# A change to a kernel

A Trainium2 kernel in raw Bass. Each change is traced through the code before it is run; then its result is given, and at the end why.

## The inputs

From the reference program:

~~~python
D_MODEL = 1024
BATCH = 1
SEQ = 256
DEPTH = 2
N_EVEN = (DEPTH + 1) // 2
N_ODD = DEPTH // 2
EPS = 1e-6
GDN_HEADS = D_MODEL // 256
GDN_DK = 128
GDN_DV = 128
GDN_CONV = 4
GDN_CHUNK = 64
SB_HEADS = D_MODEL // 128
SB_DH = 64
SB_BLOCK = 128
RET_HEADS = D_MODEL // 256
RET_DK = 256
RET_DV = 512
RET_CHUNK = 128
ROPE_BASE = 10000.0
FFN_HIDDEN = ((8 * D_MODEL // 3 + 255) // 256) * 256
GDN_QK = GDN_HEADS * GDN_DK
GDN_VW = GDN_HEADS * GDN_DV
SB_W = SB_HEADS * SB_DH
HYB_SPLITS = (GDN_QK, GDN_QK, GDN_VW, GDN_VW, GDN_HEADS, GDN_HEADS, SB_W, SB_W, SB_W)
HYB_IN = sum(HYB_SPLITS)
CONV_CH = 2 * GDN_QK + GDN_VW
MIX_W = GDN_VW + SB_W
RET_QK = RET_HEADS * RET_DK
RET_VW = RET_HEADS * RET_DV
RET_SPLITS = (RET_QK, RET_QK, RET_VW, RET_VW)
RET_IN = sum(RET_SPLITS)
MIX_WIDTH = D_MODEL
LRU_WIDTH = MIX_WIDTH // 2
LRU_BLOCKS = 8
LRU_BLOCK_DIM = LRU_WIDTH // LRU_BLOCKS
CONV_WIDTH = 4
LRU_C = 8.0
N_HEADS = 8
HEAD_DIM = (MIX_WIDTH - LRU_WIDTH) // N_HEADS
def setup_inputs(seed=0):
    out = dict(first_inputs(seed))
    for name, value in second_inputs(seed + 1).items():
        if name != "x":
            out[name + "_2"] = value
    return out
def setup_inputs(seed=0):
    import zlib
    import numpy as np
    out = dict(_drawn_inputs(seed))
    spreads = {}
    factors = {'sb_q_norm': 4.908,
     'sb_k_norm': 5.047,
     'lru_ba_2': 24.877,
     'lru_bx_2': 8.0,
     'cmp_pos_k_2': 33.556,
     'cmpk_b1_2': 50.342,
     'cmpk_b2_2': 64.0,
     'cmp_pos_v_2': 4.536,
     'cmpv_b1_2': 6.725,
     'cmpv_b2_2': 4.46,
     'gn_lru_g_2': 5.456,
     'gn_nsa_g_2': 5.116}
    for name, (base, spread) in spreads.items():
        noise = np.random.default_rng([zlib.crc32(name.encode()), seed]).standard_normal(out[name].shape)
        drawn = base * np.exp(spread * noise) if base else spread * noise
        out[name] = __import__('jax').numpy.asarray(drawn.astype(out[name].dtype))
    for name, factor in factors.items():
        out[name] = (out[name] * factor).astype(out[name].dtype)
    return out
~~~

## The kernel

This version passes the check below. Parts that the changes do not touch are left out, as marked.

~~~python
from contextlib import ExitStack
import numpy as np
import concourse.bass as bass
from concourse import mybir
F32 = mybir.dt.float32
F32R = mybir.dt.float32r
U32 = mybir.dt.uint32
ALU = mybir.AluOpType
AF = mybir.ActivationFunctionType
AX = mybir.AxisListType
P = 128
T = 256
# ... lines 13 to 35 left out
N_CST = _place(CST, [
    ("ident", 128), ("ones", 128), ("iota", 128), ("tri", 128),
# ... lines 38 to 53 left out
    def up(self, name=None):
        self.value += 1
        if name is not None:
            self.mark(name)
        return self.handle, 1
# ... lines 59 to 72 left out
    def then_inc(self, *a):
        return self
# ... lines 75 to 132 left out
def bc(v, shape):
    return v.to_broadcast(list(shape))
def quarter(i):
    return slice(i * 128, (i + 1) * 128)
def heads4(v):
    return v.rearrange("p (h t) -> p h t", h=4)
def program(nc, dr, out):
# ... lines 140 to 165 left out
    keepm, keepr = place("keep", 1024), place("keep_r", 1024, F32R, o_keep)
    o_oh = at[0]
    ohm, ohr0 = place("oh", 1024), place("oh_r0", 1024, F32R, o_oh)
# ... lines 169 to 175 left out
    ident, ones, iota, tri = (cst0[:, quarter(i)] for i in range(4))
    cact, epsc = small_v[:, 132:140], small_v[:, 140:141]
    gmat = gmem.rearrange("p (t e) -> p t e", t=T)
    def bank(i, k=1):
        return PS[:, i, :] if k == 1 else PS[:, i:i + k, :]
# ... lines 181 to 218 left out
    for l in range(2):
        units += [(dr["w_in2c"][l, i], UNIT) for i in MIX_COLS[0:8]]
        units += [(dr["w_in2a"][l][i][:, 0:280 * n], 280 * n) for i, n in enumerate((3, 3, 2))]
# ... lines 222 to 239 left out
    place_of = {j: k for k, j in enumerate(halved)}
# ... lines 241 to 264 left out
    Q = Trio("route", sem)
    Z = Trio("spread", sem)
    trios = [W, X, N, C, G, K, A, R, S, L, Q, Z]
# ... lines 268 to 291 left out
    ada_acc = {m: keepm[:, 512 * i:512 * i + 512] for i, m in enumerate(ADDED)}
# ... lines 293 to 295 left out
    M.back(m1)
    sk_qT, sk_kT = M.get(1024, (4, 256)), M.get(1024, (4, 256))
    sk_aT = M.get(3072, (8, 384))
    sk_ta, sk_sp = (v.rearrange("p a n -> p (a n)")[:, 0:768].rearrange("p (h t) -> p h t", h=2) for v in sqkv[0:2])
    gfour = [M.get(512, (4, 128)) for _ in range(23)]
    gsq = gfour[0:4]
    ktok, vb, vnew = gfour[4:6], gfour[6:8], gfour[8:10]
    ET, LT, AT = gfour[0:2], gfour[10:12], gfour[12:14]
    NT, Dm, DT = gfour[14:16], gfour[16:18], gfour[18:20]
    qd, wT, S1 = gfour[20], gfour[21], gfour[22]
    kbe, kdec = gfour[2], gfour[3]
    Xm = ET
    gb = M.get(8 * 9)
    g_, beta, gcs, gtot, eg, ekd, be = (gb[:, 8 * i:8 * i + 8] for i in range(7))
    g3, beta3, gc3, ekd3, be3 = (v.rearrange("p (a h) -> p a h", a=2) for v in (g_, beta, gcs, ekd, be))
    nf0 = ohm
    hy_tmp = gmem[:, 0:2048].rearrange("p (a n) -> p a n", a=2)
    M = Room(gmem, [(2 * FM * 256, 32768 - 10240)])
    ff_aux = M.get(NAUX * UNIT, (NAUX, UNIT))
    ff_b, ff_acc = M.get(1024, (2, 512)), M.get(1024, (2, 512))
    ff_h = M.get(2048, (2, 1024))
    sg = M.get(1024, (2, 2, 256))
    M = Room(gmem, [(0, 32768 - 10240)])
    rvqk = M.get(8192)
    rv = rvqk[:, 0:4096].rearrange("p (a n) -> p a n", a=2)
    rqk = [rvqk[:, 4096 + 2048 * i:6144 + 2048 * i].rearrange("p (k t) -> p k t", k=8) for i in range(2)]
    re_aux = M.get(NAUX * UNIT, (NAUX, UNIT))
    re_b, re_acc = M.get(1024, (2, 512)), M.get(1024, (2, 512))
    rcon = M.get(1536)
    cos, sin = rcon[:, 0:256], rcon[:, 256:512]
    dec = rcon[:, 512:1536].rearrange("p (h t) -> p h t", h=4)
    rgw = M.get(4096)
    rg = rgw.rearrange("p (a n) -> p a n", a=2)
    re_h = rgw[:, 0:2048].rearrange("p (a n) -> p a n", a=2)
    rest = M.get(2048)
    rtmp = [rest[:, 0:256], rest[:, 256:512]]
    rob = [v[:, 512 * i:512 * i + 512] for v in (keepm, ohm, crf, rcon) for i in range(2)]
    rAT = rest[:, 512:2048].rearrange("p (h t) -> p h t", h=4)
    re_tmp = rest.rearrange("p (a n) -> p a n", a=2)
    aux_of = [ff_aux, re_aux]
    FFN_BANKS = (0, 4, 6)
    bias_of, acc_of = [ff_b, re_b], [ff_acc, re_acc]
    M = Room(gmem, [(0, 32768)])
    M.get(3200)
    btok, b2v = M.get(280), M.get(128)
    al = [alr[:, 0:1024].rearrange("p (h s) -> p h s", h=8), alr[:, 1024:3072].rearrange("p (h s) -> p h s", h=8)]
    ident_r = alr[:, 3072:3200]
    ccon = M.get(246)
    cmpb = ccon[:, 0:240].rearrange("p (a h c) -> p a h c", a=2, h=8)
    cmpv, rmask = ccon[:, 240:242], ccon[:, 242:246]
    wab = M.get(1024, (8, 128))
    w1, w2 = M.get(4096, (32, 128)), M.get(256, (2, 128))
    nqT, kv = M.get(1024, (4, 256)), M.get(1024, (4, 256))
    vtok = M.get(560, (2, 280))
    lcb = M.get(4 * 259, (4, 259))
    gl, xc = M.get(1024, (4, 256)), M.get(1024, (4, 256))
    ra, ri, av = M.get(1024, (4, 256)), M.get(1024, (4, 256)), M.get(1024, (4, 256))
    a2 = lcb.rearrange("p m t -> p (m t)")[:, 0:1024].rearrange("p (m t) -> p m t", m=4)
    kin = M.get(1920, (2, 32, 30))
    hk = M.get(30)[0:64].rearrange("p (g c) -> p g c", g=2)
    hvm = M.get(256)
    hv4 = hvm[64:128].rearrange("p (g r c) -> p g r c", g=2, r=4)
    kcT, vct = M.get(30, (2, 15)), M.get(128)
    vcb = M.get(512, (2, 4, 64))
    onsa = M.get(1024, (2, 512))
    cscm = M.get(512)
    csc = cscm.rearrange("p (a h c) -> p a h c", a=2, h=8)
    pcT = M.get(512, (4, 128))
    cmx = M.get(48, (3, 2, 8))
    nmx, smx, ivx = M.get(32, (2, 2, 8)), M.get(32, (2, 2, 8)), M.get(32, (2, 2, 8))
    gates = M.get(48, (2, 24))
    gate3 = gates.rearrange("p a (h b) -> p a h b", b=3)
    ering, tring = [M.get(512) for _ in range(4)], [M.get(512) for _ in range(4)]
    nscr = M.get(512)
    assert M.spans[0][0] <= 32768 - 2048
    my = gmem[:, 32768 - 2048:32768].rearrange("p (a n) -> p a n", a=2)
    l1g, l1b = crf, ohm
    M = Room(gmem, [(16384, 32768)])
    skT, i16 = M.get(256, (2, 128)), M.get(16)
# ... lines 375 to 381 stand in the diff
    slot = M.get(384, (3, 128))
    big = M.get(2048, (128, 16))
    rsm = M.get(16)
    siu = si.bitcast(U32)
    cu3 = ci[:, 0:128].bitcast(U32).rearrange("p (h k) -> p h k", h=8)
    oh = [v.rearrange("p (j s n) -> p j s n", j=4, s=2) for v in (ohr0, ohr1)]
    oha = cr.rearrange("p (i j n) -> p i j n", i=2, j=4)
    ohaf = crf.rearrange("p (i j n) -> p i j n", i=2, j=4)
    gel = [xmem[:, i * 256:(i + 1) * 256] for i in range(8)]
    NGEL = 4
    def spills(l, e):
        return spilled[e % 8], 16 * ((16 if e % 8 < 4 else 15) * l + e // 8 + 1)
    def reloads(l, q):
        return back_in[q % 8], 16 * ((15 * l + q // 8) if q % 8 < 4 else (16 * l + q // 8 + 1))
    xo = xrf[:, 0:2048].rearrange("p (a n) -> p a n", a=2)
    l2g, l2b = xrf[:, 2048:3072], ohm
    ccr = cr.rearrange("p (i s t) -> p i s t", i=2, s=2)
    gabs = cr[:, 0:128].rearrange("p (s k n) -> p s k n", s=2, k=KD)
    def head(hh):
        return slice(64 * (hh // 4), 64 * (hh // 4) + 64), hh % 4
    lam8, lamt, qb8 = small_v[:, 76:84], small_v[:, 84:116], small_v[:, 116:124]
    rn, rt = small_v[:, 124:128], small_v[:, 128:132]
    BANKS = [(br, a, h0, 4 - 2 * a) for br, a in ((0, 1), (1, 1), (0, 0), (1, 0)) for h0 in range(0, 8, 4 - 2 * a)]
    def bank_of(st):
        br, a, h0, nh = BANKS[st]
        return br, a, h0, nh, 128 * (a + 1), st + 1 == len(BANKS) or BANKS[st + 1][0:2] != (br, a)
    pick, rest = [1.5, 1.0] * 8, [1.4] + [1.8, 1.0] * 4 + [0.8] + [1.2] * 12 + [0.7, 0.9, 2.0, 0.5]
    spread_ = [1.7, 0.75] * 34
    both = [v for i in range(68) for v in spread_[i:i + 1] + (pick + rest)[i:i + 1]]
    costs = pick[-4:] + rest + both + spread_
    PACE, done_ = [], 0
    for e in range(NEXP):
        n = 0
        while done_ + n < len(costs) and sum(costs[:done_ + n]) < sum(costs) * (e + 1) / (NEXP - 4):
            n += 1
        PACE.append(n)
        done_ += n
    def order(s):
        bg = Weave()
        s["prologue"]()
        s["first_sums"]()
        for i, (m, q) in enumerate(FIRST):
            s["modulate"](m, q)
            if i == 11:
                s["first_norm"](0)
        s["first_norm"](1)
        for p in range(6):
            for i in range(2):
                s["qkv"](p, i)
                bg.run(3)
            if p % 2:
                bg.add(s["conv"](p // 2))
        for i in range(4):
            s["gate_rows"](i)
            bg.run(3)
            if i in (1, 2):
                s["gab_rows"](i - 1)
        bg.finish()
        bg.add(s["gdn"]())
        for i, (m, q) in enumerate(SECOND):
            if i > 1:
                bg.run(3)
            s["modulate"](m, q)
        stick = s["stick"]()
        for c in range(3):
            for i in range(4):
                s["stick_rows"](c, i)
                bg.run(3)
            if c == 0:
                s["stick_q"]()
            if c == 1:
                bg.add(stick)
        for i, (m, q) in enumerate(THIRD):
            s["modulate"](m, q)
            if i % 2:
                bg.run(6)
            if i == 11:
                s["add_up"](ADDED[0])
        bg.until_done(stick)
# ... lines 461 to 610 left out
    def tensor_program(pe):
# ... lines 612 to 617 left out
        def mm(o, pairs, first=True, final=True, skip=False):
            for i, (a, b) in enumerate(pairs):
# ... lines 620 to 649 left out
        def row_unit(banks, src, i, of, n, kn, ku):
            j, hi, lo = next_unit()
            hi, lo = (v.rearrange("p (k n) -> p k n", k=kn) for v in (hi, lo))
            for a in range(2):
                ta = quarter(a)
# ... lines 655 to 658 left out
        def out_unit(b, src, k, k0, of):
            j, hi, lo = next_unit()
            for a in range(2):
                for n in range(2):
                    e = slice(512 * n, 512 * n + 512)
                    ins = mm3(bank(b + 2 * a + n), [(src[:, 0, k, quarter(a)], src[:, 1, k, quarter(a)],
                                                     hi[:, e], lo[:, e])], k == k0, k == of - 1, True)
            ins.then_inc(*W.pe.up(j))
        def out_last(b, c_of, ks, sig):
            pair = {}
            for a in range(2):
                for k in ks:
# ... lines 671 to 673 left out
                    for n in range(2):
                        e = slice(512 * n, 512 * n + 512)
                        ch, cl = c_of(k)
                        ins = mm3(bank(b + 2 * a + n), [(ch[:, quarter(a)], cl[:, quarter(a)], hi[:, e], lo[:, e])],
# ... lines 678 to 680 left out
                    elif k == ks[1]:
                        ins.then_inc(*X.pe.up(("half", sig)))
        def rows_of(src):
            return lambda k: (src[:, 0, k, :], src[:, 1, k, :])
        def turn4(b, src, t0, sig):
            for j in range(4):
                ins = pe.transpose(bank(b)[:, quarter(j)], src[:, t0 + 128 * j:t0 + 128 * j + 128], ident)
# ... lines 688 to 692 left out
        def modulate(m, q):
# ... lines 694 to 701 left out
            mm(bank(b), [(bc(cact[:, 2 * q + k:2 * q + k + 1], [P, P]), raws[j % NRAW][:, k * 512:(k + 1) * 512])
# ... lines 703 to 753 left out
        def gab_rows(step):
# ... lines 755 to 759 left out
            else:
                pe.wait_ge(*X.dve["gabT"])
                for a in range(2):
                    ins = pe.transpose(bank(2)[:, 8 * a:8 * a + 8], gabT[:, quarter(a)], ident[0:8, 0:8])
# ... lines 764 to 771 left out
        def gdn():
# ... lines 773 to 786 left out
            for a in range(2):
                for c, src in enumerate((k_, v_)):
# ... lines 789 to 791 left out
                    for hh in range(4):
                        ins = pe.transpose(bank(b)[:, quarter(hh)], src[:, hh, quarter(a)], ident)
# ... lines 794 to 796 left out
            for a in range(2):
                claim(7)
                for hh in range(4):
                    i = a * 4 + hh
                    ins = mm(bank(7)[:, quarter(hh)], [(bc(g_[:, i:i + 1], [P, P]), tri)])
# ... lines 802 to 805 left out
                for hh in range(4):
                    ins = mm(bank(4)[:, quarter(hh)], [(k_[:, hh, quarter(a)], k_[:, hh, quarter(a)])])
# ... lines 808 to 810 left out
                for hh in range(4):
                    i = a * 4 + hh
                    ins = mm(bank(5)[:, quarter(hh)], [(bc(beta[:, i:i + 1], [P, P]), ident)])
# ... lines 814 to 817 left out
                for hh in range(4):
                    ins = mm(bank(6)[:, quarter(hh)], [(k_[:, hh, quarter(a)], q_[:, hh, quarter(a)])])
# ... lines 820 to 823 left out
            for a in range(2):
                claim(4 + a)
                pe.wait_ge(*G.dve["DT", a, 6])
                for hh in range(4):
                    ins = mm(bank(4 + a)[:, quarter(hh)], [(DT[a][:, hh, :], vb[a][:, hh, :])])
# ... lines 829 to 832 left out
            for hh in range(4):
                ins = mm(bank(6)[:, quarter(hh)], [(kbe[:, hh, :], DT[1][:, hh, :])])
# ... lines 835 to 839 left out
            for hh in range(4):
                ins = mm(bank(7)[:, quarter(hh)], [(kdec[:, hh, :], vnew[0][:, hh, :])])
# ... lines 842 to 846 left out
            for hh in range(4):
                ins = mm(bank(4)[:, quarter(hh)], [(wT[:, hh, :], S1[:, hh, :])])
# ... lines 849 to 851 left out
            for a in range(2):
# ... lines 853 to 855 left out
                for hh in range(4):
# ... lines 857 to 859 left out
                    ins = mm(bank(5 + a)[:, quarter(hh)], pairs)
# ... lines 861 to 865 left out
        def levels(a):
            b1, b2 = 4 + 2 * a, 5 + 2 * a
            for lv in range(7):
# ... lines 869 to 873 left out
                for hh in range(4):
                    ins = mm(bank(b1)[:, quarter(hh)], [(NT[a][:, hh, :], ident if lv == 0 else Dm[a][:, hh, :])])
# ... lines 876 to 885 left out
                if lv < 6:
                    for hh in range(4):
                        mm(bank(b1)[:, quarter(hh)], [(DT[a][:, hh, :], Xm[a][:, hh, :])])
                    drained[b1] = G.dve["Dm", a, lv]
                for hh in range(4):
                    ins = mm(bank(b2)[:, quarter(hh)], [(Xm[a][:, hh, :], DT[a][:, hh, :])])
# ... lines 892 to 895 left out
        def stick():
            sq, sk, sv_ = sqkv
            yield
            for c, src in enumerate((sq, sk)):
# ... lines 900 to 931 left out
            for a in range(2):
                claim(2 + a)
                for hh in range(8):
                    e = slice(64 * hh, 64 * hh + 64)
                    pairs = [(sk_aT[:, hh, quarter(a)], sv_[:, 0, e])]
# ... lines 937 to 1013 left out
        def ret_products():
            pe.wait_ge(*R.dve["AT", 3])
            pe.wait_ge(*X.act["rv", 3, 1])
            for hh in range(4):
                for a in range(2):
# ... lines 1019 to 1021 left out
                    pairs = [(rAT[:, hh, quarter(a)], rv[:, 0, e])]
# ... lines 1023 to 1110 left out
        def cmp_scores(l):
# ... lines 1112 to 1115 left out
            for a in range(2):
                for m in range(4):
                    ins = mm(s8[:, a, m, :], [(nqT[:, m, quarter(a)], kcT.rearrange("p g c -> p (g c)"))])
            ins.then_inc(*S.pe.up(("s", l)))
            drained[6] = S.dve["s", l]
        def cmp_turn(l):
            claim(6)
            pe.wait_ge(*S.dve["p", l])
            for j in range(4):
                ins = pe.transpose(bank(6)[:, quarter(j)],
# ... lines 1126 to 1139 left out
        def att_scores(l, st):
# ... lines 1141 to 1146 left out
            for i in range(nh):
                pr, m = head(h0 + i)
                ins = mm(o[:, i, :], [(nqT[pr, m, quarter(a)], kv[pr, 1 + br, 0:w_])], False, i == nh - 1, True)
# ... lines 1150 to 1153 left out
        def att_turn(l, st):
# ... lines 1155 to 1157 left out
            for j in range(4):
                ins = pe.transpose(bank(b)[:, quarter(j)], ering[st % 4][:, quarter(j)], ident)
            ins.then_inc(*S.pe.up(("t", l, st)))
            drained[b] = (S.dve, S.act)[st % 2]["t", l, st]
        def att_values(l, st):
# ... lines 1163 to 1166 left out
            for i in range(nh):
                hh, v0 = h0 + i, 128 * br + 64 * ((h0 + i) // 4)
                ins = mm(bank(7)[:, 64 * hh:64 * hh + 64],
                         [(tring[st % 4][:, quarter(i * (a + 1) + s_)], vtok[:, s_, v0:v0 + 64]) for s_ in range(a + 1)])
# ... lines 1171 to 1180 left out
        def lru_norm(l):
            claim(5)
            pe.wait_ge(*L.act["sq", l])
            for a in range(2):
                ins = mm(bank(5)[:, a:a + 1], [(ra[:, m, quarter(a)], ones[:, 0:1]) for m in range(4)])
# ... lines 1186 to 1196 left out
        def first_half(l, a, units_):
            for k, j, hi, lo in units_:
                for n in range(2):
                    e = slice(512 * n, 512 * n + 512)
                    ins = mm3(bank(2 + 2 * a + n), [(xr[:, 0, k, quarter(a)], xr[:, 1, k, quarter(a)], hi[:, e], lo[:, e])],
# ... lines 1202 to 1238 left out
        def scan(l):
            pe.wait_ge(sub_in[l], 32)
            for p in range(8):
# ... lines 1242 to 1244 left out
                for a in range(2):
                    for c in range(2):
                        ins = mm(bank(b)[:, quarter(2 * a + c)], [(pqT[:, 2 * p + c, quarter(a)], skT[:, c, :])])
# ... lines 1248 to 1252 left out
        def router(l, a):
# ... lines 1254 to 1257 left out
            for j in range(3):
                ins = pe.transpose(bank(3)[:, quarter(j)], slot[:, j, :], ident)
            ins.then_inc(*Q.pe.up(("slot", l, a)))
            drained[3] = Q.dve["keep", l, a]
            yield
        def spread(l, a):
            pe.wait_ge(*Q.dve["keep", l, a])
            for i in range(34):
                yield
                if 0 < i < 33:
                    g = (i - 1) % 2
                    claim(4 + 2 * g, 5 + 2 * g)
                    pe.wait_ge(*Z.dve["oh", l, a, i - 1])
                    pe.wait_ge(*Z.act["oh", l, a, i - 1])
                    for j in range(4):
                        ins = mm(bank(4 + 2 * g + j // 2)[:, 256 * (j % 2):256 * (j % 2) + 256],
                                 [(oha[:, g, j, :], oh[g][:, j].rearrange("p s n -> p (s n)"))])
                    ins.then_inc(*Z.pe.up((l, a, i - 1)))
                    drained[4 + 2 * g] = drained[5 + 2 * g] = Z.dve["g", l, a, i - 1]
# ... lines 1277 to 1283 left out
        def peer_v(l, e):
# ... lines 1285 to 1292 left out
            for a in range(2):
                for n in range(2):
                    v = slice(n * 512, (n + 1) * 512)
                    ins = mm3(bank(2 * a + n), [(ccr[:, c, 0, quarter(a)], ccr[:, c, 1, quarter(a)], hi[:, v], lo[:, v])],
# ... lines 1297 to 1315 left out
    def scalar_program(act):
# ... lines 1317 to 1352 left out
        def hi_of(tag, dst, a, g, b):
            act.wait_ge(*N.pe[tag, "t", a, g])
            f(dst[:, 0, 4 * g:4 * g + 4, quarter(a)], bank(b).rearrange("p (k t) -> p k t", k=4),
# ... lines 1356 to 1491 left out
        def stick():
# ... lines 1493 to 1499 left out
            for c, dst in enumerate((sk_qT, sk_kT)):
# ... lines 1501 to 1554 left out
        def ffn_gate(l, m):
            s_ = sg[:, m % 2, 0, :]
            act.wait_ge(*X.dve["sum", l, m])
            f(s_, s_, AF.Silu).then_inc(*X.act.up(("silu", l, m)))
# ... lines 1559 to 1637 left out
        def cmp_hidden(l):
            act.wait_ge(*S.pe["h", l])
            for i in range(2):
# ... lines 1641 to 1644 left out
                else:
                    act.wait_ge(*zeroed[l, "hv"])
                    f(hv4[:, :, :, 0:15], bc(h.unsqueeze(2), [64, 2, 4, 15]), AF.Gelu_apprx_tanh,
# ... lines 1648 to 1656 left out
        def lru_decay(l):
            for j, (dst, bias) in enumerate(((ra, "ba"), (ri, "bx"))):
# ... lines 1659 to 1764 left out
        def spread(l, a):
            act.wait_ge(*Q.dve["keep", l, a])
            for i in range(34):
                if i < 32:
                    g = i % 2
                    if i > 1:
                        act.wait_ge(*Z.pe[l, a, i - 2])
                    elif a:
                        act.wait_ge(*Z.pe[l, 0, 30 + i])
                    for j in range(4):
                        tk = 128 * a + 4 * i + j
                        f(ohaf[:, g, j, :], iota, AF.Square, bias=keep[:, 1, tk:tk + 1]).then_inc(*Z.act.up())
                    act.wait_ge(*Z.act.now)
                    f(oha[:, g, :, :], ohaf[:, g, :, :], AF.Relu, scale=-1.0,
                      bias=1.0).then_inc(*Z.act.up(("oh", l, a, i)))
                if i > 1:
                    g, t4 = 4 + 2 * (i % 2), 128 * a + 4 * (i - 2)
                    act.wait_ge(*Z.pe[l, a, i - 2])
                    f(gmat[:, t4:t4 + 4, :].rearrange("p (b j) e -> p b j e", b=2),
                      bank(g, 2).rearrange("p b (j s e) -> p b j s e", j=2, s=2)[:, :, :, 1, :],
                      AF.Copy).then_inc(*Z.act.up(("g", l, a, i - 2)))
# ... lines 1786 to 1834 left out
    def vector_program(dve):
        ahead = Ahead()
        def ts(o, a, s1, s2, op0, op1=None):
            if op1 is None:
                return dve.tensor_scalar(o, a, s1, None, op0)
            return dve.tensor_scalar(o, a, s1, s2, op0, op1)
        def tt(o, a, b, op):
            return dve.tensor_tensor(o, a, b, op)
        def stt(o, a, s, b, op0, op1):
            return dve.scalar_tensor_tensor(out=o, in0=a, scalar=s, in1=b, op0=op0, op1=op1)
        def own(T_):
            dve.wait_ge(*T_.dve.now)
        def split(step=1):
            for j in ahead.to_split(step):
# ... lines 1849 to 1857 left out
                for a_, b_, c_ in first:
                    stt(lo[:, a_:b_], raws[j % NRAW][:, a_:b_], c_, hi[:, a_:b_].bitcast(F32), ALU.mult, ALU.subtract)
                if c is None:
                    tt(lo[:, a:b], raws[j % NRAW][:, a:b], hi[:, a:b].bitcast(F32), ALU.subtract).then_inc(*W.dve.up(j))
                else:
                    stt(lo[:, a:b], raws[j % NRAW][:, a:b], c, hi[:, a:b].bitcast(F32), ALU.mult,
# ... lines 1864 to 1866 left out
        def zero(v, shape=None):
            o = ones[:, 0:1]
            for _ in range(len(shape or ()) - 2):
                o = o.unsqueeze(2)
            return ts(v, bc(o, shape or [v.shape[0], v.shape[1]]), 0.0, None, ALU.mult)
        def root(T_, name, v, scale, eps):
            own(T_)
            ts(v, v, scale, eps, ALU.mult, ALU.add).then_inc(*T_.dve.up((name, "var")))
            dve.wait_ge(*T_.act[name, "root"])
            dve.reciprocal(v, v).then_inc(*T_.dve.up((name, "rstd")))
        def inverse_root(T_, name, v, scale, eps):
            own(T_)
            ts(v, v, scale, eps, ALU.mult, ALU.add).then_inc(*T_.dve.up((name, "var")))
            dve.wait_ge(*T_.act[name, "root"])
        def newton(T_, name, y, v, t):
# ... lines 1882 to 1884 left out
            ts(y.bitcast(U32), t.bitcast(U32), -1.0, float(0x5f3759df), ALU.mult, ALU.add).then_inc(*T_.dve.up())
            for i in range(3):
# ... lines 1887 to 1889 left out
                stt(t, t, -0.5, v, ALU.mult, ALU.mult).then_inc(*T_.dve.up())
                own(T_)
                stt(y, t, 1.5, y, ALU.add, ALU.mult).then_inc(*T_.dve.up(name if i == 2 else None))
        def softplus(T_, name, v, tmp):
# ... lines 1894 to 1896 left out
            stt(a, v, -1.0, v, ALU.mult, ALU.max).then_inc(*T_.dve.up((name, "abs")))
            dve.wait_ge(*T_.act[name, "exp"])
            ts(w, a, 1.0, None, ALU.add).then_inc(*T_.dve.up((name, "w")))
            dve.wait_ge(*T_.act[name, "ln"])
            ts(w, w, -1.0, None, ALU.add).then_inc(*T_.dve.up())
            own(T_)
            ts(m, w, 0.0, None, ALU.is_equal).then_inc(*T_.dve.up())
# ... lines 1904 to 1914 left out
            stt(v, v, 0.0, q, ALU.max, ALU.add).then_inc(*T_.dve.up((name, "sp")))
        def lo_of(tag, dst, a, g, b):
            d = dst[:, :, 4 * g:4 * g + 4, quarter(a)]
# ... lines 1918 to 1920 left out
        def prologue():
            dve.wait_ge(start_in, 16)
            dve.wait_ge(col_in, 16)
            ts(epsc, ones[:, 0:1], EPS, None, ALU.mult).then_inc(*G.dve.up("epsc"))
# ... lines 1925 to 1927 left out
            for l in range(2):
                ts(lam8[:, 4 * l:4 * l + 4], col(f"lam{l}", 0, 4), -1.0, None, ALU.mult).then_inc(*L.dve.up())
                ts(qb8[:, 4 * l:4 * l + 4], col(f"bin{l}", 8, 4), 0.125, None, ALU.mult).then_inc(*L.dve.up())
            softplus(L, "lam", lam8, lamt)
            own(L)
            ts(lam8, lam8, -8.0, None, ALU.mult).then_inc(*L.dve.up("lam"))
        def first_sums():
            v, t, y = (small_v[:, i:i + 2] for i in (2, 4, 0))
            dve.wait_ge(*N.act["hyb", "sq", 1])
            ts(v, v, 1.0 / D, EPS, ALU.mult, ALU.add).then_inc(*N.dve.up())
            newton(N, ("hyb", "rstd"), y, v, t)
        def modulate(m, q):
# ... lines 1940 to 1943 left out
            if m in ADDED:
# ... lines 1945 to 1947 left out
                for k in range(2):
                    r, c = raws[j % NRAW][:, k * 512:(k + 1) * 512], cact[:, 2 * q + k:2 * q + k + 1]
                    if q + k == 0:
                        ts(acc, r, c, None, ALU.mult).then_inc(*X.dve.up())
                    else:
                        own(X)
                        stt(acc, r, c, acc, ALU.mult, ALU.add).then_inc(*X.dve.up(("used", j) if k else None))
                if q == 3:
                    X.dve.mark(("acc", m))
            elif q == 3:
# ... lines 1958 to 1964 left out
                if m in (2, 3):
                    own(X)
                    stt(d, d, 1.0, hy_nm[:, 512 * (m - 2):512 * (m - 2) + 512], ALU.add,
# ... lines 1968 to 1971 left out
                    for a in range(2):
                        stt(hy_h[:, a, e], x[:, a, e], small_v[:, a:a + 1], hy_aa[:, e], ALU.mult,
# ... lines 1974 to 1986 left out
        def stick_q():
            tmp = sk_aT.rearrange("p h t -> p (h t)")[:, 0:1024]
            dve.wait_ge(hyb_in, 112)
            stt(sbq, sbq, 0.125, sbk, ALU.mult, ALU.mult).then_inc(*K.dve.up())
# ... lines 1991 to 1996 left out
        def ada_norm(tag):
# ... lines 1998 to 2009 left out
            for a in range(2):
                v = ss[:, a:a + 1]
                dve.wait_ge(*N.act[tag, "sq", a])
                ts(v, v, 1.0 / D, EPS, ALU.mult, ALU.add).then_inc(*N.dve.up((tag, "var", a)))
# ... lines 2014 to 2017 left out
                for g in range(2):
                    e = slice(512 * g, 512 * g + 512)
                    stt(h[:, a, e], h[:, a, e], v, sh[:, e], ALU.mult, ALU.add).then_inc(*N.dve.up((tag, "h", a, g)))
# ... lines 2021 to 2030 left out
        def conv(c):
            dve.wait_ge(*X.act["qkv", 2 * c + 1])
            own(C)
            for m in range(4):
                d = qkv[c][:, m, :]
                for j in range(4):
                    wc = col("hconv", j * 12 + c * 4 + m)
                    s = hy_cb[c][:, m, j:j + 256]
                    if j == 0:
                        ts(d, s, wc, None, ALU.mult).then_inc(*C.dve.up())
                    else:
                        own(C)
                        stt(d, s, wc, d, ALU.mult, ALU.add).then_inc(*C.dve.up(("cv", c) if m == j == 3 else None))
# ... lines 2044 to 2061 left out
        def gdn():
# ... lines 2063 to 2065 left out
            tt(g3, gab[:, :, 0:4], bc(dtb.unsqueeze(1), [P, 2, 4]), ALU.add).then_inc(*G.dve.up())
            dve.wait_ge(*X.act["gate", 1])
            for a in range(2):
                g4 = gate[:, a, :].rearrange("p (h e) -> p h e", h=4)
                tt(g4, g4, bc(gdnn.unsqueeze(1), [P, 4, 128]), ALU.mult).then_inc(*G.dve.up("gate" if a else None))
# ... lines 2071 to 2075 left out
            stt(g3, g3, -1.0, bc(nea.unsqueeze(1), [P, 2, 4]), ALU.mult, ALU.mult).then_inc(*G.dve.up("g"))
            for i in range(4):
# ... lines 2078 to 2081 left out
                stt(v, v, f, tmp, ALU.mult, ALU.mult).then_inc(*G.dve.up("unit qk" if i == 3 else None))
# ... lines 2083 to 2091 left out
            for a in range(2):
                yield
                dve.wait_ge(*G.pe["tok", a, 1])
                tt(vb[a], heads4(bank(6)), bc(beta3[:, a, :].unsqueeze(2), [P, 4, 128]),
# ... lines 2096 to 2099 left out
            tt(kbe, ktok[1], bc(be3[:, 1, :].unsqueeze(2), [P, 4, 128]), ALU.mult).then_inc(*G.dve.up())
            tt(kdec, ktok[0], bc(ekd3[:, 0, :].unsqueeze(2), [P, 4, 128]), ALU.mult).then_inc(*G.dve.up())
            for a in range(2):
                dve.wait_ge(*G.pe["gr", a])
                gr = heads4(bank(7))
                for hh in range(4):
                    i = a * 4 + hh
                    stt(ET[a][:, hh, :], gr[:, hh, :], gcs[:, i:i + 1], maskneg, ALU.subtract,
# ... lines 2108 to 2142 left out
            for a in range(2):
                for hh in range(4):
                    i, e = 4 * a + hh, slice(128 * hh, 128 * hh + 128)
                    stt(oab[:, a, e], oab[:, a, e], ss[:, i:i + 1], gate[:, a, e], ALU.mult,
                        ALU.mult).then_inc(*G.dve.up(("done", a) if hh == 3 else None))
                yield
        def masked(a, lv):
            mask = bc(con[:, 4 + lv, :].unsqueeze(1), [P, 4, 128])
            own(G)
            tt(NT[a], LT[a], mask, ALU.mult).then_inc(*G.dve.up(("NT", a, lv)))
        def levels(a):
            idb = bc(ident.unsqueeze(1), [P, 4, 128])
# ... lines 2155 to 2176 left out
        def stick():
# ... lines 2178 to 2185 left out
            for c in range(2):
                v = sqkv[c].rearrange("p a (h e) -> p (a h) e", e=64)
                tt(v, v, bc(ss[:, 16 * c:16 * c + 16].unsqueeze(2), [P, 16, 64]),
                   ALU.mult).then_inc(*K.dve.up("k" if c else None))
                if c == 0:
                    own(K)
                    tt(v, v, bc(sbq.unsqueeze(1), [P, 16, 64]), ALU.mult).then_inc(*K.dve.up("q"))
            yield
            for c, dst in enumerate((sk_qT, sk_kT)):
# ... lines 2195 to 2197 left out
            mk = bc(sbmask.unsqueeze(1), [P, 2, 128])
# ... lines 2199 to 2204 left out
            for g0 in range(0, 8, 2):
# ... lines 2206 to 2209 left out
                stt(sk_sp, z, 0.0, sk_ta, ALU.max, ALU.add).then_inc(*K.dve.up())
# ... lines 2211 to 2218 left out
                ts(sk_aT[:, g0:g0 + 2, :], z, 0.0, None, ALU.min).then_inc(*K.dve.up(("min", g0)))
# ... lines 2220 to 2222 left out
        def hybrid_turn(g):
# ... lines 2224 to 2229 left out
            stt(top(2), top(2), 1.0, nf0, ALU.add, ALU.mult).then_inc(*X.dve.up())
        def residual(name, gt, tmp):
            ahead.step()
            for a in range(2):
                dve.wait_ge(*(done() if a else X.pe["half", name]))
# ... lines 2235 to 2247 left out
        def mods(part):
            own_b, acc = bias_of[part], acc_of[part]
            def row_(n):
                if is_scale(n):
# ... lines 2252 to 2255 left out
                    stt(d, bank(3 if part == 0 else 7), 1.0, d, ALU.add, ALU.mult).then_inc(*A.dve.up(("row", n)))
            dve.wait_ge(*A.dve["zero", part])
            for n in MOD_PARTS[part]:
                i = n % 2
                for q in range(4):
# ... lines 2261 to 2267 left out
                    for k in range(2):
                        if q + k:
                            own(A)
                        stt(acc[:, i, :], slot_[:, k * 512:(k + 1) * 512], cact[:, 2 * q + k:2 * q + k + 1],
# ... lines 2272 to 2288 left out
        def ffn_product(l, m):
            s_ = sg[:, m % 2]
            dve.wait_ge(*X.act["silu", l, m])
            tt(s_[:, 0, :], s_[:, 0, :], s_[:, 1, :], ALU.mult).then_inc(*X.dve.up(("gu", l, m)))
# ... lines 2293 to 2343 left out
        def ret_root():
            ss = small_v[:, 0:8]
            dve.wait_ge(*R.act["sq", 3, 1])
            ts(ss, ss, 1.0 / 512, EPS, ALU.mult, ALU.add).then_inc(*R.dve.up())
            newton(R, "rstd", small_v[:, 16:24], ss, small_v[:, 8:16])
        def ret_scale(j):
# ... lines 2350 to 2353 left out
            stt(v, rob[j], small_v[:, 16 + 4 * a + hh:17 + 4 * a + hh], v, ALU.mult, ALU.mult).then_inc(*R.dve.up(("og", j)))
# ... lines 2355 to 2376 left out
        def mix_conv(l, m):
# ... lines 2378 to 2380 left out
            for j in range(4):
                s, wc = lcb[:, m, j:j + 256], col(f"conv{l}", j * 4 + m)
                if j == 0:
                    ts(d, s, wc, col(f"convb{l}", m), ALU.mult, ALU.add).then_inc(*L.dve.up())
                else:
                    own(L)
                    stt(d, s, wc, d, ALU.mult, ALU.add).then_inc(*L.dve.up(("xc", l) if m == j == 3 else None))
        def cmp_hidden(l):
            pass
        def cmp_out(l):
# ... lines 2391 to 2395 left out
            tt(vcb, bc(vct.rearrange("p (g e) -> p g e", g=2).unsqueeze(2), [P, 2, 4, 64]),
               bc(rmask.unsqueeze(1).unsqueeze(3), [P, 2, 4, 64]), ALU.mult).then_inc(*S.dve.up(("vcb", l)))
        def lru_gates(l):
            pass
        def lru_decay(l):
            dve.wait_ge(*L.act["r", l, 0])
            tt(ra, ra, bc(lam8[:, 4 * l:4 * l + 4].unsqueeze(2), [P, 4, 256]), ALU.mult).then_inc(*L.dve.up(("ra", l)))
# ... lines 2403 to 2406 left out
        def lru_input(l):
            dve.wait_ge(*L.act["a2", l])
            stt(ra, a2, 1.0, ra, ALU.add, ALU.mult).then_inc(*L.dve.up(("u2", l)))
# ... lines 2410 to 2424 left out
        def lru_norm(l):
            dve.wait_ge(*L.pe["ss", l])
            ts(rt[:, 0:2], bank(5)[:, 0:2], 1.0 / 512, LN_EPS, ALU.mult, ALU.add).then_inc(*L.dve.up(("ss", l)))
            newton(L, ("rms", l), rn[:, 0:2], rt[:, 0:2], rt[:, 2:4])
        def cmp_scores(l):
# ... lines 2430 to 2441 left out
            tt(e, e, bc(mx.unsqueeze(3), [P, 2, 8, 15]), ALU.subtract).then_inc(*S.dve.up(("d", l)))
        def cmp_weights(l):
# ... lines 2444 to 2453 left out
            tt(inv, inv, bc(cmpv.unsqueeze(2), [P, 2, 8]), ALU.mult).then_inc(*S.dve.up())
            own(S)
            tt(e, e, bc(inv.unsqueeze(3), [P, 2, 8, 15]), ALU.mult).then_inc(*S.dve.up(("p", l)))
# ... lines 2457 to 2476 left out
        def att_values(l, st):
# ... lines 2478 to 2491 left out
            tt(tmp, bank(7).rearrange("p (h e) -> p h e", h=8), bc(inv.unsqueeze(2), [P, 8, 64]),
# ... lines 2493 to 2497 left out
        def mix_sum_a(l, n):
# ... lines 2499 to 2501 left out
            for a in range(2):
                v = my[:, a, 512 * n:512 * n + 512]
                stt(v, bank(a), rn[:, a:a + 1], v, ALU.mult, ALU.add).then_inc(*X.dve.up(("out a", l, n, a)))
# ... lines 2505 to 2514 left out
        def layer_norm(tag, src, g, b_, split_):
# ... lines 2516 to 2524 left out
            for a in range(2):
                dve.wait_ge(*(done() if a else X.pe["half", tag]))
                for i in range(2):
                    v = src[:, a, 512 * i:512 * i + 512]
                    if tag[0] == "l1":
                        stt(v, bank(2 + 2 * a + i), rn[:, 2 + a:3 + a], v, ALU.mult,
                            ALU.add).then_inc(*X.dve.up(("mix out", tag[1], 2 * a + i)))
                    else:
                        stt(v, xo[:, a, 512 * i:512 * i + 512], ALPHA, bank(2 * a + i), ALU.mult,
# ... lines 2534 to 2540 left out
                ts(mv[:, 2 * a + 1:2 * a + 2], mv[:, 2 * a + 1:2 * a + 2], 1.0, LN_EPS, ALU.mult,
                   ALU.add).then_inc(*N.dve.up((tag, "var", a)))
            for a in range(2):
# ... lines 2544 to 2546 left out
                stt(x[:, a, :], src[:, a, :], mv[:, 2 * a:2 * a + 1], g, ALU.subtract, ALU.mult).then_inc(*N.dve.up())
                own(N)
                stt(x[:, a, :], x[:, a, :], mv[:, 2 * a + 1:2 * a + 2], b_, ALU.mult,
# ... lines 2550 to 2561 left out
        def scan(l):
            dve.wait_ge(sub_in[l], 32)
            ts(rsm, i16, 0.0, None, ALU.mult).then_inc(*Q.dve.up())
# ... lines 2565 to 2569 left out
        def top16(heads, rows_of):
            for h in heads:
                pair = rows_of(h)
                at_ = [Q.dve.now, Q.dve.now]
                for step in range(5):
                    if step == 3:
                        yield
                    for r, (vals, v16, i16_) in enumerate(pair):
                        dve.wait_ge(*at_[r])
                        if step in (0, 3):
                            ins = dve.max(v16[:, 8 * (step // 3):8 * (step // 3) + 8], vals)
                        elif step in (1, 4):
                            o = 8 * (step // 4)
                            ins = dve.max_index(i16_[:, o:o + 8], v16[:, o:o + 8], vals)
                        else:
                            ins = dve.match_replace(vals, v16[:, 0:8], vals, -3.0e38)
                        ins.then_inc(*Q.dve.up())
                        at_[r] = Q.dve.now
                yield
        def router(l, a):
            if a:
                yield from top16(list(range(8)), lambda p: pair_of(a, p))
            own(Q)
            dve.tensor_copy(sif, siu).then_inc(*Q.dve.up())
            s4 = sv.rearrange("p (h c) k -> p h c k", c=2)
            tt(cand[:, :, 0:16], bc(s4[:, :, 0, 0:1], [P, 8, 16]), s4[:, :, 1, :], ALU.add).then_inc(*Q.dve.up())
            tt(cand[:, :, 16:72].rearrange("p h (a b) -> p h a b", a=7), bc(s4[:, :, 0, 1:8].unsqueeze(3), [P, 8, 7, 8]),
               bc(s4[:, :, 1, 0:8].unsqueeze(2), [P, 8, 7, 8]), ALU.add).then_inc(*Q.dve.up())
            yield
            tt(cand[:, :, 72:80], s4[:, :, 0, 8:16], bc(s4[:, :, 1, 0:1], [P, 8, 8]), ALU.add).then_inc(*Q.dve.up())
            yield
            own(Q)
            yield from top16([0, 2, 4, 6], lambda h: [(cand[:, hh, :], cv[:, hh, :], cu3[:, hh, :]) for hh in (h, h + 1)])
            cf = ci[:, 0:128].bitcast(U32)
            hi = ci[:, 128:256].bitcast(U32)
            past, ix, jx = slot[:, 0, :], slot[:, 1, :], slot[:, 2, :]
            own(Q)
            ts(hi, cf, -8.0, 0.0, ALU.add, ALU.max).then_inc(*Q.dve.up())
            ts(past, cf, -72.0, 0.0, ALU.add, ALU.max).then_inc(*Q.dve.up())
            own(Q)
            dve.tensor_single_scalar(hi, hi, 3, ALU.logical_shift_right).then_inc(*Q.dve.up())
            own(Q)
            stt(ix, hi, 1.0, hi, ALU.min, ALU.add).then_inc(*Q.dve.up())
            own(Q)
            stt(jx, ix, -8.0, cf, ALU.mult, ALU.add).then_inc(*Q.dve.up())
            tt(hi, hi, past, ALU.add).then_inc(*Q.dve.up())
            own(Q)
            tt(cf, jx, past, ALU.subtract).then_inc(*Q.dve.up())
            f3 = sif.rearrange("p (h c) k -> p h c k", c=2)
            for c, src in ((0, hi), (1, cf)):
                fl = slot[:, 2, :]
                own(Q)
                dve.tensor_copy(fl, src).then_inc(*Q.dve.up())
                own(Q)
                for g in range(2):
                    r = slice(64 * g, 64 * g + 64)
                    tt(big[:, r, :], bc(fl[:, r].unsqueeze(2), [P, 64, 16]), bc(i16.unsqueeze(1), [P, 64, 16]),
                       ALU.is_equal).then_inc(*Q.dve.up())
                    yield
                own(Q)
                for g in range(2):
                    bh = big[:, 64 * g:64 * g + 64, :].rearrange("p (h s) k -> p h s k", h=4)
                    tt(bh, bh, bc(f3[:, 4 * g:4 * g + 4, c, :].unsqueeze(2), [P, 4, 16, 16]),
                       ALU.mult).then_inc(*Q.dve.up())
                    yield
                own(Q)
                for g in range(2):
                    r = slice(64 * g, 64 * g + 64)
                    dve.tensor_reduce(slot[:, c, r], big[:, r, :], AX.X, ALU.add).then_inc(*Q.dve.up())
                    yield
            gt = slot[:, 2, :].rearrange("p (h k) -> p h k", h=8)
            own(Q)
            tt(gt, cv, bc(cv[:, :, 0:1], [P, 8, 16]), ALU.subtract).then_inc(*Q.dve.up(("cv", l, a)))
            yield
            dve.wait_ge(*Q.act["gate", l, a])
            dve.tensor_reduce(rsm[:, 0:8], gt, AX.X, ALU.add).then_inc(*Q.dve.up())
            own(Q)
            dve.reciprocal(rsm[:, 8:16], rsm[:, 0:8]).then_inc(*Q.dve.up())
            own(Q)
            tt(gt, gt, bc(rsm[:, 8:16].unsqueeze(2), [P, 8, 16]), ALU.mult).then_inc(*Q.dve.up())
            own(Q)
            ts(slot[:, 1, :], slot[:, 1, :], -1.0, None, ALU.mult).then_inc(*Q.dve.up(("slot", l, a)))
            yield
            yield
# ... lines 2654 to 2662 stand in the diff
            dve.wait_ge(*Q.dve["keep", l, a])
            for i in range(34):
                if i < 32:
                    g = i % 2
                    if i > 1:
                        dve.wait_ge(*Z.pe[l, a, i - 2])
                    elif a:
                        dve.wait_ge(*Z.pe[l, 0, 30 + i])
                    elif g:
# ... lines 2672 to 2680 stand in the diff
                    g = 4 + 2 * (i % 2)
                    dve.wait_ge(*Z.act["g", l, a, i - 2])
                    d = gmat[:, t4:t4 + 4, :].rearrange("p (b j) e -> p b j e", b=2)
                    tt(d, d, bank(g, 2).rearrange("p b (j s e) -> p b j s e", j=2, s=2)[:, :, :, 0, :],
                       ALU.add).then_inc(*Z.dve.up(("g", l, a, i - 2)))
                yield
        def peer_u(l, e):
            split()
        def weigh(l, e):
            if e < 4:
                dve.wait_ge(*X.act["gelu", l, BACK[e]])
            else:
                dve.wait_ge(*reloads(l, e))
            if e == 0:
                own(Z)
            tt(gel[e % 8], gel[e % 8], gmat[:, :, BACK[e]], ALU.mult).then_inc(*X.dve.up(("w", l, e)))
        def halve(l, e):
            dve.wait_ge(*X.act["c", l, e])
            tt(ccr[:, e % 2, 1, :], gel[e % 8], ccr[:, e % 2, 0, :].bitcast(F32),
               ALU.subtract).then_inc(*X.dve.up(("c", l, e)))
        def peer_turn(l):
            weigh(l, 0)
            halve(l, 0)
            weigh(l, 1)
        def peer_v(l, e):
            if e + 2 < NEXP:
                weigh(l, e + 2)
            if e + 1 < NEXP:
                halve(l, e + 1)
                split()
        def peer_end(l):
            pass
        order({"prologue": prologue, "first_sums": first_sums, "first_norm": first_norm, "modulate": modulate, "ada_norm": ada_norm, "qkv": qkv_, "conv": conv,
               "gate_rows": gate_rows, "gab_rows": gab_rows, "stick_rows": stick_rows, "gdn": gdn, "stick_q": stick_q, "stick": stick, "add_up": add_up,
               "hybrid_turn": hybrid_turn, "hybrid_out": hybrid_out, "mods": mods, "ffn_in": ffn_in,
               "ffn_out": ffn_out_, "ret_qk": ret_qk, "ret_scores": ret_scores, "ret_v": ret_v,
               "ret_products": ret_products, "ret_g": ret_g, "ret_root": ret_root, "ret_scale": ret_scale, "ret_turn": ret_turn, "ret_out": ret_out_,
               "mix_start": mix_start, "mix_col": mix_col, "mix_rows": mix_rows, "mix_conv": mix_conv,
               "cmp_hidden": cmp_hidden, "cmp_out": cmp_out, "cmp_scores": cmp_scores, "cmp_turn": cmp_turn,
               "cmp_values": cmp_values, "lru_gates": lru_gates, "lru_decay": lru_decay, "lru_powers": lru_powers,
               "lru_input": lru_input, "lru_scan": lru_scan, "lru_y": lru_y, "lru_norm": lru_norm,
               "att_scores": att_scores, "att_exp": att_exp, "att_turn": att_turn, "att_values": att_values,
               "mix_out_a": mix_out_a, "mix_sum_a": mix_sum_a, "nsa_turn": nsa_turn, "mix_half": mix_half, "mix_out": mix_out,
               "layer_norm": layer_norm, "peer_start": peer_start, "peer_q": peer_q, "scan": scan,
               "router": router, "spread": spread, "peer_u": peer_u, "peer_turn": peer_turn, "peer_v": peer_v,
               "peer_end": peer_end})
    def sync_program(sp):
        n_load = [0]
        def load():
            j = n_load[0]
            n_load[0] += 1
            if j >= NU:
                return
            if j >= NRAW:
                k = j - NRAW
                sp.wait_ge(*(X.dve["used", k] if k in added else (W.pe if k in plain else W.dve)[k]))
            src, n = units[j]
            sp.dma_start(raws[j % NRAW][:, 0:n], src).then_inc(raw_in[j % NRAW], 16)
        def reload(l, e):
            if e >= NEXP:
                return
            if e == 4:
                sp.wait_ge(*Z.dve["g", l, 1, 31])
            if e >= 8:
                sp.wait_ge(*X.dve["c", l, e - 8])
            sp.wait_ge(*spills(l, BACK[e]))
            sp.dma_start(gel[e % 8], gs[BACK[e]]).then_inc(back_in[e % 8], 16)
        for j in range(NRAW):
            load()
        for j in range(NU):
            for l in range(2):
                if j == base_v[l] - NEXP - 16:
                    sp.wait_ge(*N.dve[("l1", l), "x", 1])
                    sp.dma_start(xs, xmem).then_inc(xs_out[l], 16)
                if j == base_v[l] - 1:
                    for e in range(4, 8):
                        reload(l, e)
                if base_v[l] < j < base_v[l] + NEXP:
                    reload(l, j - base_v[l] + 7)
            load()
# ... lines 2761 to 2764 left out
    def pool_program(pool):
# ... lines 2766 to 2782 left out
        def aux(part):
            load(top(5 if part == 0 else 8), row("nm1" if part == 0 else "nf1"), nm1_in)
            for n in MOD_PARTS[part]:
# ... lines 2786 to 2791 left out
                load(bias_of[part][0:1, n % 2, :], dr["rows"][o:o + 512].unsqueeze(0), bias_in[n % 2])
# ... lines 2793 to 2805 left out
        for l in range(2):
# ... lines 2807 to 2823 left out
            for i, (src, pos) in enumerate(((0, "posk"), (3, "posv"))):
                for g in range(2):
                    r = slice(64 * g, 64 * g + 64)
                    k4 = kv[r, src, :].rearrange("p (c l) -> p l c", l=16)
                    for half in range(2):
                        pb = bc(col(f"{pos}{l}", 16 * half, 16)[r].unsqueeze(2), [64, 16, 15])
                        if i + g + half:
                            pool.wait_ge(*kin_made.now)
                        pool.tensor_tensor(kin[r, i, 16 * half:16 * half + 16, 15 * g:15 * g + 15],
                                           k4[:, :, half:half + 15], pb,
                                           ALU.add).then_inc(*kin_made.up(l if i + g + half == 3 else None))
# ... lines 2835 to 2842 left out
            pool.wait_ge(*Z.dve["g", l, 1, 31])
# ... lines 2844 to 2870 left out
def constants():
# ... lines 2872 to 2878 left out
    put("iota", np.tile(i, (P, 1)))
# ... lines 2880 to 2924 left out
def arrays_of(inp):
# ... lines 2926 to 2954 left out
    for l in range(2):
# ... lines 2956 to 2964 left out
        for j, n in enumerate("kv"):
# ... lines 2966 to 2974 left out
        for j, n in enumerate(("lru_wa_2", "lru_wx_2")):
# ... lines 2976 to 3020 left out
~~~

## The check

Each version is built for the chip and then run in the instruction-level simulator with its race detector on. The run must end, and the outputs must be finite and agree with the reference within bounds. A version can fail by a data race, a semaphore race, a deadlock, NaN or inf, wrong values, a read of memory that it has not written, or a refusal by the build. The simulator fills memory that was never written with NaN and refuses most reads of bytes that still belong to an earlier tile.

## Change 1, to the kernel above

~~~diff
--- before.py
+++ after.py
@@ -375,7 +375,7 @@
     pqT = gmem[:, 0:4096].rearrange("p (i t) -> p i t", i=16)
     sc2 = [M.get(2048, (16, 128)) for _ in range(2)]
     keep = keepm.rearrange("p (j t) -> p j t", j=4)
-    gate_hi = keepr[:, 512:768]
+    gate2 = keepr[:, 512:1024].rearrange("p (s t) -> p s t", s=2)
     sv, si, sif = M.get(256, (16, 16)), M.get(256, (16, 16)), M.get(256, (16, 16))
     cand = M.get(640, (8, 80))
     cv, ci = M.get(128, (8, 16)), M.get(256)
@@ -2654,9 +2654,9 @@
             dve.wait_ge(*Q.pe["slot", l, a])
             dve.tensor_copy(keep[:, 0:2, quarter(a)],
                             bank(3)[:, 0:256].rearrange("p (j t) -> p j t", j=2)).then_inc(*Q.dve.up())
-            dve.tensor_copy(gate_hi[:, quarter(a)], bank(3)[:, 256:384]).then_inc(*Q.dve.up())
+            dve.tensor_copy(gate2[:, 0, quarter(a)], bank(3)[:, 256:384]).then_inc(*Q.dve.up())
             own(Q)
-            tt(keep[:, 3, quarter(a)], bank(3)[:, 256:384], gate_hi[:, quarter(a)].bitcast(F32),
+            tt(gate2[:, 1, quarter(a)], bank(3)[:, 256:384], gate2[:, 0, quarter(a)].bitcast(F32),
                ALU.subtract).then_inc(*Q.dve.up(("keep", l, a)))
             yield
         def spread(l, a):
@@ -2672,9 +2672,9 @@
                         dve.wait_ge(xs_out[l], 16)
                     for j in range(4):
                         tk = slice(128 * a + 4 * i + j, 128 * a + 4 * i + j + 1)
-                        for s_, half in enumerate((gate_hi.bitcast(F32), keep[:, 3, :])):
-                            ts(oh[g][:, j, s_, :], iota, keep[:, 0, tk], half[:, tk], ALU.is_equal,
-                               ALU.mult).then_inc(*Z.dve.up(("oh", l, a, i) if j == 3 and s_ else None))
+                        stt(oh[g][:, j, :, :], bc(iota.unsqueeze(1), [P, 2, 128]), keep[:, 0, tk],
+                            bc(gate2[:, :, tk].bitcast(F32), [P, 2, 128]), ALU.is_equal,
+                            ALU.mult).then_inc(*Z.dve.up(("oh", l, a, i) if j == 3 else None))
                 yield
                 if i > 1:
                     t4 = 128 * a + 4 * (i - 2)
~~~

### Trace

1. The hunks, in order.
- Hunk 1: `gate_hi = keepr[:, 512:768]` becomes `gate2 = keepr[:, 512:1024]` viewed as [128, 2, 256], dtype F32R.
- Hunk 2 (VectorE `router`): the copy out of `bank(3)[:, 256:384]` goes to `gate2[:, 0, quarter(a)]`; the low half is written to `gate2[:, 1, quarter(a)]` in place of `keep[:, 3, quarter(a)]`. Semaphore `Q.dve`, same increments.
- Hunk 3 (VectorE `spread`): two `ts` per `j` become one `stt` onto `oh[g][:, j, :, :]`, with inputs `iota`, `keep[:, 0, tk]`, `gate2[:, :, tk]`. Semaphore `Z.dve`, four increments per trip in place of eight.

2. Addresses. `keepm, keepr = place("keep", 1024), place("keep_r", 1024, F32R, o_keep)` places both names at `o_keep`, and the passing code treats `gate_hi` as row 2. With `keep` = `"p (j t) -> p j t", j=4`, row 2 is columns 512..767 and row 3 is 768..1023. `gate2[:, 0]` is 512..767, the old `gate_hi`; `gate2[:, 1]` is 768..1023, the old `keep[:, 3]`. For a=0 the low half lands on 768..895, for a=1 on 896..1023. No new bytes, no new space.

3. Who writes `gate2` before its first read? In `router`, the copy writes s=0 under `keep_r`, `own(Q)` waits for it, and `tt` reads it and writes s=1, now also under `keep_r`, marking `("keep", l, a)`. `spread` opens with `dve.wait_ge(*Q.dve["keep", l, a])`. The reads are at tk = 128a+4i+j: a=0, i=0 gives 0..3; i=16 gives 64..67; i=31 gives 124..127; a=1 gives 128..255. All lie inside `quarter(a)`, written in both halves under the name that is read.

4. Does another reader of `keep[:, 3]` remain under `keepm`? ScalarE `spread` reads only `keep[:, 1, tk:tk + 1]`; TensorE `spread` reads `oha` and `oh`. The printed lines show no other reader. `ada_acc` and `rob` use the same bytes in earlier phases, and the position of the write in the program has not moved.

5. Legality of the changed `tt`. One input is in PSUM, one in SBUF. The Trainium skill, "PSUM — Partial Sum Buffer", allows VectorE at most one tensor input from PSUM; this has one. The output is now F32R. `halve` has the same form, `tt(ccr[:, e % 2, 1, :], gel[...], ccr[..., 0, :].bitcast(F32), ALU.subtract)`, a low half written beside its high half, and the copy two lines above already writes F32R through `keepr` from VectorE.

6. Does the F32R output change the value? Before, the low half was stored in fp32 and then passed through `ts` into `oh`, whose name `ohr0` is F32R; it was multiplied by 0 or 1 and rounded on that write. Now it is rounded on the earlier write, multiplied by 0 or 1, and rounded again, which leaves an already rounded number unchanged. TensorE receives the same numbers.

7. The new `stt`. `oh[g]` is `"p (j s n) -> p j s n", j=4, s=2`, so n = 1024/8 = 128 and the output is [128, 2, 128]. `in0` is `iota.unsqueeze(1)`, [128, 1, 128], broadcast to [128, 2, 128]. `in1` is `gate2[:, :, tk]`; `tk` is a slice of length one, giving [128, 2, 1] with step 256, broadcast along the last dim. The same broadcast form stands in `bc(cmpv.unsqueeze(2), [P, 2, 8])`. The result is (iota == keep0[tk]) × gate2[s, tk], with s=0 high and s=1 low, the order of the old `enumerate`. All patterns have two free dims.

8. Partitions. The Trainium skill, "VectorE: DVE Perf Modes", states that the compiler refuses a `scalar_tensor_tensor` whose SBUF inputs, pointer scalar included, start on different partitions, and warns of a hang for inputs in different quadrants. `iota`, `keep[:, 0, tk]` and `gate2` all start at partition 0 with 128 partitions. Neither case arises.

9. Semaphores. The mark `("oh", l, a, i)` moves from j=3, s=1 to the j=3 instruction, still the last of the trip. At i=0 the count rises by 4 and the mark is the fourth increment; trip i=2 adds `("g", l, a, 0)` after its four. Waits go by name: `pe.wait_ge(*Z.dve["oh", l, a, i - 1])`, `Z.dve["g", l, 1, 31]`, `own(Z)`. The wait demands a count that includes all four increments of the trip, since every `stt` increments. `mark` itself is left out. No wait was removed with the inner loop.

10. Neighbours. The four `stt` write disjoint `j` slices and read nothing the others write. Reuse of `oh[g]`: trip i=2 waits `Z.pe[l, a, 0]`, i=31 waits `Z.pe[l, a, 29]`, a=1 trips 0 and 1 wait `Z.pe[l, 0, 30 + i]`; all unchanged. `router(l, 1)` woven beside `spread(l, 0)` writes columns 640..767 and 896..1023, while the reads touch 512+tk and 768+tk with tk < 128: disjoint. The number of `yield`s is unchanged, so the weave is the same.

11. Weighing. No fault follows from the steps. The riskiest new access is the broadcast read of `gate2[:, :, tk]` as a stream operand, closed by `dve.wait_ge(*Q.dve["keep", l, a])` and by both halves being written under `keep_r`. A residual risk is a builder check on the `stt` operand forms. The version is expected to pass.

Verdict before the run: it passes the check (chance of passing: 88 in 100).

### Result

The version passed the check. It also gave the right result on a Trainium2 chip.

## Why change 1 passed

A near version read memory that it had not written, or went out of bounds:

~~~text
RuntimeError: Attempt to read data for sbuf tensor keep_63 (id: 20) accessed memory that's potentially conflicting with
  - keep_r_64 (line 148, 
~~~

From that version to this one:

~~~diff
--- before.py
+++ after.py
@@ -376,5 +376,5 @@
     sc2 = [M.get(2048, (16, 128)) for _ in range(2)]
     keep = keepm.rearrange("p (j t) -> p j t", j=4)
-    gate_hi = keepr[:, 512:768]
+    gate2 = keepr[:, 512:1024].rearrange("p (s t) -> p s t", s=2)
     sv, si, sif = M.get(256, (16, 16)), M.get(256, (16, 16)), M.get(256, (16, 16))
     cand = M.get(640, (8, 80))
@@ -2655,7 +2655,7 @@
             dve.tensor_copy(keep[:, 0:2, quarter(a)],
                             bank(3)[:, 0:256].rearrange("p (j t) -> p j t", j=2)).then_inc(*Q.dve.up())
-            dve.tensor_copy(gate_hi[:, quarter(a)], bank(3)[:, 256:384]).then_inc(*Q.dve.up())
+            dve.tensor_copy(gate2[:, 0, quarter(a)], bank(3)[:, 256:384]).then_inc(*Q.dve.up())
             own(Q)
-            tt(keep[:, 3, quarter(a)], bank(3)[:, 256:384], gate_hi[:, quarter(a)].bitcast(F32),
+            tt(gate2[:, 1, quarter(a)], bank(3)[:, 256:384], gate2[:, 0, quarter(a)].bitcast(F32),
                ALU.subtract).then_inc(*Q.dve.up(("keep", l, a)))
             yield
@@ -2674,5 +2674,5 @@
                         tk = slice(128 * a + 4 * i + j, 128 * a + 4 * i + j + 1)
                         stt(oh[g][:, j, :, :], bc(iota.unsqueeze(1), [P, 2, 128]), keep[:, 0, tk],
-                            bc(keep[:, 2:4, tk], [P, 2, 128]), ALU.is_equal,
+                            bc(gate2[:, :, tk].bitcast(F32), [P, 2, 128]), ALU.is_equal,
                             ALU.mult).then_inc(*Z.dve.up(("oh", l, a, i) if j == 3 else None))
                 yield
~~~

`keepm` and `keepr` are two names for the same 1024 columns at `o_keep`. The simulator refuses most reads under one name of bytes last written under the other, this `stt`'s among them; this rule comes from the check and from the near version's message, not from a skill page.

The fused `stt` needs both halves in one operand, columns 512..1023. The near version read them as `bc(keep[:, 2:4, tk], [P, 2, 128])`, under `keep`. Row 2, columns 512..767, had been written by `dve.tensor_copy(gate_hi[:, quarter(a)], ...)` through `keepr`. The message names that pair of tensors: a read of `keep_63` conflicting with `keep_r_64`. It names no instruction, but the diffs show that the near version differs from the passing kernel only in the fused `stt`, whose operand `keep[:, 2:4, tk]` is the one new read under `keep`.

This version reads `gate2[:, :, tk].bitcast(F32)`, under `keep_r`, and moves the low half's write from `keep[:, 3, quarter(a)]` to `gate2[:, 1, quarter(a)]`, columns 768..1023. Both halves are then written and read under one name, while the scalar `keep[:, 0, tk]` stays written and read under `keep`. Without the moved write the mirrored conflict would be expected (not run). The original kernel was protected because each `ts` read its half under the name that wrote it.

Order holds through `dve.wait_ge(*Q.dve["keep", l, a])`, marked on the `tt`. The near version on a chip: not run.

The trace in hindsight. Step 3 decided it: both halves are written under `keep_r`, the name that the `stt` reads, before the wait on `("keep", l, a)`. Step 9 is wrong in one detail: it lists `own(Z)` among the waits that go by name, but `own` waits on `T_.dve.now`, not on a named mark; the step's conclusion stands.

Step 2 rested on the left-out body of `place`, step 4 on printed readers only, step 9 on the left-out `mark`. Step 5 took `cr` as F32R, and step 6 assumed that an F32R write rounds, and that a second rounding changes nothing; no printed line states this. Step 10 assumed a weave that is left out.

The result settles the doubt of step 11: the build accepts the `stt` operand forms and the F32R output of the `tt`, and the values agree in the simulator and on the chip.

To carry over. When a change fuses reads of neighbouring rows into one operand and the buffer has two names at one address, as `keepm` and `keepr` do, check that every row covered was last written under the name that the new operand reads.
